# A change to a kernel

A Trainium2 kernel in raw Bass. Each change is traced through the code before it is run; then its result is given, and at the end why.

## The inputs

From the reference program:

~~~python
D_MODEL = 1024
BATCH = 1
SEQ = 1024
DEPTH = 1
DEC_BATCH = 1
DEC_SEQ = 64
PAST_LEN = 2048
CHUNK = 64
Q_BLOCK = 128
EPS = 1e-6
NEG_INF = -1e30
SSM_WIDTH = D_MODEL // 2
SSM_GROUP = 16
SSM_GROUPS = SSM_WIDTH // SSM_GROUP
SSM_STATE = 64
DT_MIN = 0.001
DT_MAX = 0.1
N_HEADS = 8
HEAD_DIM = 64
ATTN_WIDTH = N_HEADS * HEAD_DIM
IDX_HEADS = 8
IDX_DIM = 32
IDX_WEIGHT_SCALE = (IDX_HEADS * IDX_DIM) ** -0.5
TOPK_MAX = 256
N_GROUPS = 4
EXPERTS_PER_GROUP = 4
N_EXPERTS = N_GROUPS * EXPERTS_PER_GROUP
EXPERT_DIM = 256
TOP_K_IN_GROUP = 2
IN_SPLITS = (SSM_WIDTH, ATTN_WIDTH, HEAD_DIM, HEAD_DIM, IDX_HEADS * IDX_DIM, IDX_DIM, IDX_HEADS, D_MODEL, D_MODEL)
IN_WIDTH = sum(IN_SPLITS)
IN_OFFSETS = tuple(int(o) for o in np.cumsum(IN_SPLITS)[:-1])
kernel_name = 'chunk_causal_s5_dsa_hmoe_step'
~~~

The reference program's inputs, by name, type and shape:

~~~text
x_prompt: float32 [1, 1024, 1024]
x_sample: float32 [1, 64, 1024]
cache_k: float32 [1, 1, 2048, 64]
cache_v: float32 [1, 1, 2048, 64]
cache_kidx: float32 [1, 1, 2048, 32]
state_ssm_re: float32 [1, 1, 32, 64]
state_ssm_im: float32 [1, 1, 32, 64]
c_prompt: float32 [1, 1024]
c_sample: float32 [1, 1024]
w_ada: float32 [1, 1024, 6144]
b_ada: float32 [1, 6144]
w_in: float32 [1, 1024, 3496]
ssm_a_re: float32 [1, 32, 64]
ssm_a_im: float32 [1, 32, 64]
ssm_log_dt: float32 [1, 32]
ssm_b_re: float32 [1, 32, 64, 16]
ssm_b_im: float32 [1, 32, 64, 16]
ssm_c_re: float32 [1, 32, 16, 64]
ssm_c_im: float32 [1, 32, 16, 64]
ssm_d: float32 [1, 512]
w_glu: float32 [1, 512, 2048]
q_gain: float32 [1, 64]
k_gain: float32 [1, 64]
kidx_gain: float32 [1, 32]
w_attn_out: float32 [1, 512, 1024]
w_out: float32 [1, 1024, 1024]
w_route_group: float32 [1, 1024, 4]
b_route_group: float32 [1, 4]
w_route_expert: float32 [1, 1024, 16]
b_route_expert: float32 [1, 16]
w_gate: float32 [1, 16, 1024, 256]
w_up: float32 [1, 16, 1024, 256]
w_down: float32 [1, 16, 256, 1024]
~~~

## The kernel

This version passes the check below. Parts that the changes do not touch are left out, as marked.

~~~python
import math
from contextlib import ExitStack
import concourse.bass as bass
from concourse import mybir
F32 = mybir.dt.float32
BF16 = mybir.dt.bfloat16
I32 = mybir.dt.int32
U32 = mybir.dt.uint32
ALU = mybir.AluOpType
ACT = mybir.ActivationFunctionType
AX = mybir.AxisListType
P = 128
D = 1024
KD = D // P
SEQ, DEC = 1024, 64
NT = SEQ + DEC
PT = SEQ // P
TILES = PT + 1
PAST = 2048
CB = PAST // P
# ... lines 21 to 23 left out
H, HD = 8, 64
IH, ID = 8, 32
TOPK = 256
G, ST, J = 32, 64, 16
PAIR = G // 2
T = 8
NCH = SEQ // T
SCH = DEC // T
# ... lines 32 to 38 left out
RW = OFF_GA - OFF_R
# ... lines 40 to 45 left out
        self.engine, self.sem, self.n = engine, sem, 0
# ... lines 47 to 56 left out
        def _(pool):
            step = Chain(pool, made)
            step(nc.gpsimd.memset(m.ident[:, :], 0.0))
            step(nc.gpsimd.affine_select(out=m.ident[:, :], in_=m.ident[:, :], compare_op=ALU.not_equal,
                                         fill=1.0, base=0, pattern=[[-1, P]], channel_multiplier=1))
            nc.gpsimd.memset(m.ones[:, :], 1.0)
            step(nc.gpsimd.memset(m.tri[:, :], 1.0))
            step(nc.gpsimd.affine_select(out=m.tri[:, :], in_=m.tri[:, :], compare_op=ALU.is_gt,
                                         fill=0.0, base=0, pattern=[[1, P]], channel_multiplier=-1))
def adaln_and_norm(nc, m, A):
    with ExitStack() as ctx:
        sb = lambda name, shape: ctx.enter_context(nc.sbuf_tensor(name, shape, F32))
# ... lines 69 to 82 left out
        c_in, c_t, c_s, ps, rowc, colt, colc = (m.sem("ad_" + k) for k in (
            "c_loaded", "c_transposed", "c_silu", "psum_ready", "rows_copied", "columns_transposed", "columns_copied"))
        sq, dv, sr, xnr, tr, evd, eva = (m.sem("n1_" + k) for k in (
            "sumsq", "dve_chain", "root", "xn_ready", "transposed", "evacuated_by_dve", "evacuated_by_act"))
        wsrc = A.w_ada.rearrange("(k p) n -> p k n", p=P)
        with nc.Block() as block:
            @block.sync
            def _(sp):
                def load_x(t):
                    src = A.x_prompt[0, t * P:(t + 1) * P, :] if t < PT else A.x_sample[0, :, :]
                    sp.dma_start(x[0:rows_of(t), t, :], src).then_inc(x_in[t], 16)
# ... lines 94 to 109 left out
            def _(pe):
                pe.wait_ge(c_in, 48)
                nc.tensor.transpose(m.ps[:, 7, 0:2 * KD], c16[:, :], m.ident[0:2 * KD, 0:2 * KD]).then_inc(c_t, 1)
# ... lines 113 to 123 left out
                for t in range(TILES):
# ... lines 125 to 134 left out
                    i.then_inc(tr, 1)
            @block.scalar
            def _(act):
# ... lines 138 to 151 left out
                for t in range(TILES):
                    r, s = rows_of(t), int(t == PT)
                    act.wait_ge(tr, t + 1)
# ... lines 155 to 159 left out
            def _(dve):
# ... lines 161 to 177 left out
                for t in range(TILES):
                    r, s = rows_of(t), int(t == PT)
                    dve.wait_ge(tr, t + 1)
# ... lines 181 to 184 left out
def bc(ap, axis, n):
    shape = list(ap.shape)
    return ap.unsqueeze(axis).broadcast_to(shape[:axis] + [n] + shape[axis:])
def project(nc, m, A, O):
    with ExitStack() as ctx:
        sb = lambda name, shape: ctx.enter_context(nc.sbuf_tensor(name, shape, F32))
# ... lines 191 to 195 left out
        kk = sb("pj_kk", [P, 2, 2, HD])
        ki4 = sb("pj_ki4", [P, 2, 4, ID])
# ... lines 198 to 202 left out
        qr, tokr, sqr, msr, rtr = (m.sem("pj_" + n) for n in ("qr_psum", "tok_copied", "squared", "mean", "root"))
        nr, tr, ev, chain = (m.sem("pj_" + n) for n in ("normalised", "transposed", "evacuated", "dve_chain"))
# ... lines 205 to 208 left out
        with nc.Block() as block:
            @block.sync
            def _(sp):
                sp.dma_start(gk[:, :], A.k_gain.broadcast_to([P, HD])).then_inc(gl, 16)
                sp.dma_start(gki[:, :], A.kidx_gain.broadcast_to([P, ID])).then_inc(gl, 16)
                sp.dma_start(gqr[:, :], A.q_gain.broadcast_to([2, HD])).then_inc(gl, 16)
                for t in range(TILES):
# ... lines 216 to 221 left out
                    sp.dma_start(vo, tok[0:r, t % 2, V0:V0 + HD]).then_inc(vst[t % 2], 16)
                    sp.wait_ge(nr, t + 1)
                    sp.dma_start(ko, kk[0:r, t % 2, 0, :]).then_inc(kst[t % 2], 16)
                    sp.dma_start(kio, ki4[0:r, t % 2, 0, :]).then_inc(kst[t % 2], 16)
                sp.wait_ge(ev, TILES)
# ... lines 227 to 235 left out
            def _(pe):
                def transposes(t):
                    r = rows_of(t)
                    pe.wait_ge(nr, t + 1)
                    if t:
                        pe.wait_ge(ev, t)
                    for j in range(8):
                        src = (qn[0:r, t % 2, j * P:(j + 1) * P] if j < 4 else
# ... lines 244 to 246 left out
                    i.then_inc(tr, 1)
                pe.wait_ge(gl, 48)
                nc.tensor.transpose(m.ps[0:HD, 7, 0:2], gqr[:, :], m.ident[0:2, 0:2]).then_inc(gqt, 1)
                pe.wait_ge(gqe, 1)
                pe.wait_ge(wl, 48)
                for t in range(TILES):
# ... lines 253 to 261 left out
                    i.then_inc(qr, 1)
# ... lines 263 to 272 left out
            def _(act):
                act.wait_ge(gqt, 1)
                nc.scalar.copy(gq[0:HD, :], m.ps[0:HD, 7, 0:1])
                nc.scalar.copy(gq[HD:P, :], m.ps[0:HD, 7, 1:2]).then_inc(gqe, 1)
                for t in range(TILES):
                    r = rows_of(t)
                    act.wait_ge(qr, t + 1)
                    if t >= 2:
                        act.wait_ge(nr, t - 1)
                        act.wait_ge(vst[t % 2], 16 * (t // 2))
                        act.wait_ge(tr, t - 1)
# ... lines 284 to 286 left out
                    nc.scalar.copy(tok[0:r, t % 2, 512:TW], m.ps[0:r, b + 1, 0:RW]).then_inc(tokr, 1)
# ... lines 288 to 295 left out
                    src = m.ps[0:r, 4 + t % 2, :]
                    if t < T:
                        i = nc.scalar.copy(m.u[:, :, t, :], src.rearrange("c (g j) -> c g j", j=J))
                    else:
                        i = nc.scalar.copy(m.us[:, :], src)
                    i.then_inc(ue, 1)
            @block.vector
            def _(dve):
                step = Chain(dve, chain)
                def evacuate(t):
                    r = rows_of(t)
                    sl = slice(t * P, t * P + r)
                    dve.wait_ge(tr, t + 1)
# ... lines 309 to 312 left out
                    nc.vector.tensor_copy(m.kT[:, sl], b[:, 2, 0:r])
                    nc.vector.tensor_copy(m.kiT[:, sl], b[:, 3, 0:r]).then_inc(ev, 1)
                dve.wait_ge(gl, 48)
                dve.wait_ge(gqe, 1)
                for t in range(TILES):
# ... lines 318 to 320 left out
                    nc.vector.tensor_reduce(ss[:, 0:9], sq[0:r, 0:576].rearrange("p (h d) -> p h d", d=HD), AX.X, ALU.add)
# ... lines 322 to 324 left out
                    nc.vector.tensor_scalar(ms[:, 0:9], ss[:, 0:9], 1.0 / HD, EPS, ALU.mult, ALU.add)
                    nc.vector.tensor_scalar(ms[:, 9:10], ss[:, 9:10], 1.0 / ID, EPS, ALU.mult, ALU.add).then_inc(msr, 1)
                    dve.wait_ge(rtr, t + 1)
                    step(nc.vector.reciprocal(rs, rt))
                    if t >= 2:
                        dve.wait_ge(tr, t - 1)
                        dve.wait_ge(kst[t % 2], 32 * (t // 2))
                    row = tok[0:r, t % 2, :]
                    nc.vector.tensor_tensor(qn[0:r, t % 2, :].rearrange("p (h d) -> p h d", d=HD),
                                            row[:, 0:512].rearrange("p (h d) -> p h d", d=HD),
                                            bc(rs[:, 0:8], 2, HD), ALU.mult)
                    nc.vector.scalar_tensor_tensor(kk[0:r, t % 2, :, :], bc(row[:, K0:K0 + HD], 1, 2), rs[:, 8:9],
                                                   bc(gk[0:r, :], 1, 2), ALU.mult, ALU.mult)
                    nc.vector.scalar_tensor_tensor(ki4[0:r, t % 2, :, :], bc(row[:, KI0:KI0 + ID], 1, 4), rs[:, 9:10],
                                                   bc(gki[0:r, :], 1, 4), ALU.mult, ALU.mult)
                    nc.vector.tensor_scalar(m.wi[0:r, t, :], row[:, WI0:WI0 + IH], (IH * ID) ** -0.5, None, ALU.mult)
                    vd = m.v[:, t, :] if t < PT else m.vs[0:DEC, CB, :]
                    nc.vector.tensor_copy(vd, row[:, V0:V0 + HD]).then_inc(nr, 1)
# ... lines 343 to 398 stand in the diff
ROUND = 1.5 * 2.0 ** 23
PI_BELOW = 3.1415925
class ComplexSteps:
    def __init__(self, nc, step):
        self.nc, self.step = nc, step
    def mul(self, out_re, out_im, a_re, a_im, b_re, b_im, tmp, negate_im=False):
        v, step = self.nc.vector, self.step
        step(v.tensor_tensor(tmp, a_re, b_re, ALU.mult))
        step(v.tensor_tensor(out_re, a_im, b_im, ALU.mult))
        step(v.tensor_tensor(out_re, tmp, out_re, ALU.subtract))
        step(v.tensor_tensor(tmp, a_re, b_im, ALU.mult))
        step(v.tensor_tensor(out_im, a_im, b_re, ALU.mult))
# ... lines 411 to 413 left out
def ssm_parameters(nc, m, A):
# ... lines 415 to 417 left out
    with ExitStack() as ctx:
        sb = lambda name, shape: ctx.enter_context(nc.sbuf_tensor(name, shape, F32))
# ... lines 420 to 428 left out
        idle = m.zT[:, :, :].rearrange("p a n -> p (a n)")
        wt = idle[:, 0:2 * PAIR * P].rearrange("p (c q t j) -> p c q t j", c=2, q=PAIR, t=T)
        tmp = sb("sp_tmp", [P, PAIR * NCH // 2])
        ksb = m.kernel_rows = idle[0:J, 0:G * P].rearrange("j (g n) -> j g n", g=G)
        dd = m.tokqi[0:J, :, :].rearrange("j a n -> j (a n)").rearrange("j (g i) -> j g i", g=G)
        ld, lc = m.sem("sp_loaded"), m.sem("sp_c_loaded")
        ldp, chain, tr, trd = m.sem("sp_dt_rows"), m.sem("sp_dve_chain"), m.sem("sp_transposed"), m.sem("sp_copied")
# ... lines 436 to 438 left out
        arow = idle[0:2, G * P:G * P + AC]
# ... lines 440 to 447 left out
        def load_c(engine, j):
            a = (A.ssm_c_re, A.ssm_c_im)[j]
            for q in range(PAIR):
                dst = cin[J * (q % 8):J * (q % 8 + 1), j, q // 8, :].rearrange("j (g p) -> j g p", g=2)
                engine.dma_start(dst, a[2 * q:2 * q + 2].rearrange("g j p -> j g p")).then_inc(lc if j == 0 else lc1, 16)
# ... lines 453 to 456 left out
        with nc.Block() as block:
            @block.sync
            def _(sp):
                for j, a in enumerate((A.ssm_a_re, A.ssm_a_im)):
                    sp.dma_start(rows[:, j, :], a.rearrange("(q g) p -> q (g p)", g=2)).then_inc(ld, 16)
                for j, a in enumerate((A.state_ssm_re, A.state_ssm_im)):
                    sp.dma_start(rows[:, 2 + j, :], a[0].rearrange("(q g) p -> q (g p)", g=2)).then_inc(ld, 16)
                sp.dma_start(ldt[:, :], A.ssm_log_dt.rearrange("(q g) -> q g", g=2)).then_inc(ld, 16)
                for j, a in enumerate((A.ssm_b_re, A.ssm_b_im)):
                    sp.dma_start(b[:, j, :, :], a.rearrange("(q g) p j -> (g p) q j", g=2)).then_inc(lc, 16)
                load_c(sp, 0)
                sp.dma_start(dd[:, :, :].rearrange("j g i -> j (g i)"),
                             A.ssm_d.rearrange("(o n) -> o n", o=1).broadcast_to([J, 512])).then_inc(lc, 16)
                for i in range(2, len(ada)):
                    sp.wait_ge(aps, i - 1)
                    load_mod_weights(sp, i)
            @block.gpsimd
            def _(pool):
                load_c(nc.gpsimd, 1)
                nc.gpsimd.memset(m.M[:, :, :], 0.0).then_inc(mz, 1)
            @block.tensor
            def _(pe):
# ... lines 479 to 503 left out
                i.then_inc(tr, 1)
# ... lines 505 to 509 left out
                i.then_inc(tr, 1)
# ... lines 511 to 531 left out
            def _(act):
# ... lines 533 to 544 left out
                for i, j in enumerate(ada):
# ... lines 546 to 548 left out
                    nc.scalar.copy(arow, m.ps[0:2, 6 + i % 2, 0:AC]).then_inc(aev, 1)
# ... lines 550 to 553 left out
            def _(dve):
# ... lines 555 to 557 left out
                dve.wait_ge(ld, 80)
                v.tensor_copy(rows[:, 4, :].rearrange("q (g p) -> q g p", g=2), bc(ldt[:, :], 2, ST)).then_inc(ldp, 1)
                dve.wait_ge(tr, 1)
# ... lines 561 to 613 left out
                dve.wait_ge(tr, 2)
# ... lines 615 to 651 left out
def ssm_scan(nc, m, A, O):
    GQ, PQ = G // 4, PAIR // 4
    with ExitStack() as ctx:
        sb = lambda name, shape: ctx.enter_context(nc.sbuf_tensor(name, shape, F32))
# ... lines 656 to 665 left out
        usl, m.zst = ([m.sem(f"sc_{n}{i}") for i in range(2)] for n in ("us_loaded", "z_stored"))
        m.fst, mst = m.sem("sc_last_stored"), m.sem("sc_m_stored")
        zst, fst, yst = m.zst, m.fst, m.us[:, 0:2 * P].rearrange("p (b n) -> p b n", b=2)
        up, ue, zp, chain, hr, yp, ye, ypt, zte, fin, fp, fe, zero = (m.sem("sc_" + n) for n in (
# ... lines 670 to 678 left out
        with nc.Block() as block:
            @block.sync
            def _(sp):
                def store_z(q):
                    sp.wait_ge(zte, q + 1)
                    dst = m.z_dram.rearrange("(c t) n -> c t n", t=T)
                    for g in range(GQ):
                        at = (GQ // 2 * (g % 2) + g // 2) * SCH
                        sp.dma_start(dst[:, :, q * P + g * J:q * P + (g + 1) * J],
                                     yst[at:at + SCH, q % 2, :].rearrange("c (t i) -> c t i", i=J)).then_inc(zst[q % 2], 16)
# ... lines 689 to 698 left out
                for j, o in enumerate((O.ssm_re_prompt, O.ssm_im_prompt, O.ssm_re_sample, O.ssm_im_sample)):
                    sp.dma_start(o[0, 0].rearrange("(q g) p -> q (g p)", g=2), lastT[:, j, :]).then_inc(fst, 16)
            @block.gpsimd
            def _(pool):
                for q in range(4):
                    load_us(nc.gpsimd, 1, q)
            @block.tensor
            def _(pe):
                def inputs(q):
                    if q:
                        pe.wait_ge(zc, q)
                    for g in range(GQ):
                        src = m.u[:, GQ * q + g, :, :].rearrange("c t j -> c (t j)")
# ... lines 712 to 726 left out
                    i.then_inc(zp, 1)
# ... lines 728 to 766 left out
            def _(act):
# ... lines 768 to 776 left out
                for q in range(4):
# ... lines 778 to 786 left out
                    if q >= 2:
                        act.wait_ge(zst[q % 2], 16 * GQ)
                    nc.scalar.copy(yst[:, q % 2, :], m.ps[0:GQ * SCH, 5, 0:P]).then_inc(zte, 1)
# ... lines 790 to 792 left out
            def _(dve):
# ... lines 794 to 799 left out
                for q in range(4):
                    dve.wait_ge(zp, q + 1)
                    zr, zi, tr, ti = (z[:, j, :, :] for j in range(4))
# ... lines 803 to 809 left out
                    step(v.tensor_tensor(tr, zr, rc, ALU.mult))
                    step(v.tensor_tensor(ti, zi, rs, ALU.mult))
                    step(v.tensor_tensor(tr, tr, ti, ALU.add))
# ... lines 813 to 817 left out
                    step(v.tensor_tensor_scan(flat(zr), dec, flat(tr), 0.0, ALU.mult, ALU.add))
# ... lines 819 to 830 left out
                dve.wait_ge(hr, 4)
                v.tensor_copy(last[:, :, 0:1], last[:, :, 0:1]).then_inc(fin, 1)
                dve.wait_ge(fp, 1)
                v.tensor_copy(lastT[:, :, :].rearrange("q a n -> q (a n)"), m.ps[0:PAIR, 7, :]).then_inc(fe, 1)
SEL = range(2, PT)
SC_COL = {t: P * sum(j + 1 for j in range(2, t)) for t in SEL}
SC_SAMPLE = P * sum(j + 1 for j in SEL)
SC_W = SC_SAMPLE + PAST + DEC
MK_COL = {t: P * sum(j + 1 for j in range(t)) for t in range(PT)}
MK_SAMPLE = P * sum(j + 1 for j in range(PT))
MK_W = MK_SAMPLE + PAST + DEC
def keys_of(t):
# ... lines 843 to 850 stand in the diff
        sb = lambda name, shape: ctx.enter_context(nc.sbuf_tensor(name, shape, F32))
        relu = sb("ix_relu", [P, 4, 1024])
        qz = sb("ix_q", [P, 2, IH, P])
        qs = sb("ix_q_sample", [P, IH // 2, P])
        ws = sb("ix_w_sample", [P, IH // 2])
# ... lines 856 to 868 stand in the diff
                nc.gpsimd.memset(qs[:, :, :], 0.0)
# ... lines 870 to 876 stand in the diff
                        if t == PT:
                            j = nc.gpsimd.tensor_copy(qs[rows, x, :].rearrange("p (a n) -> p a n", a=2), m.qiT[rows, :, SEQ:NT])
                        else:
                            j = nc.gpsimd.tensor_copy(qz[rows, i % 2, x:IH:4, :], m.qiT[rows, :, t * P:(t + 1) * P])
# ... lines 881 to 887 stand in the diff
                        pe.wait_ge(rl, n - 3)
                    src, q = (m.kiTs, qs[:, h, :]) if t == PT else (m.kiT, qz[:, i % 2, h, :])
                    for c, (k, x) in enumerate(pieces(w, 512)):
                        j = nc.tensor.matmul(m.ps[:, 2 * (n % 4) + c, 0:x], q, src[:, k0 + k:k0 + k + x], start=True, stop=True)
                    j.then_inc(ps, 1)
# ... lines 893 to 898 stand in the diff
                    src = m.ps[:, 2 * (n % 4):2 * (n % 4) + 2, :].rearrange("p b n -> p (b n)")
# ... lines 900 to 907 stand in the diff
                    dve.wait_ge(rl, n + 1)
                    if h == 0:
                        i = nc.vector.tensor_scalar(sc, relu[:, n % 4, 0:w], wt, None, ALU.mult)
                    else:
                        i = nc.vector.scalar_tensor_tensor(sc, relu[:, n % 4, 0:w], wt, sc, ALU.mult, ALU.add)
                    i.then_inc(acc, 1)
                    dve.wait_ge(acc, n + 1)
                    if t < PT and h == IH - 1:
                        nc.vector.memset(m.sc[0:DEC, c + w - DEC:c + w], NEG)
                dve.wait_ge(ol, 16)
                total = m.sc[0:DEC, SC_SAMPLE:SC_SAMPLE + PAST + DEC]
                nc.vector.tensor_tensor(total, total, other[:, :], ALU.add)
SPANS = ((0, 512), (512, 512), (1024, DEC))
def select_keys_and_gates(nc, m, A):
# ... lines 922 to 925 left out
    parts = ((GB, 0, KD, kp(A.w_in), OFF_GB, m.hT), (GA, 8, KD, kp(A.w_in), OFF_GA, m.hT),
             (GG, 16, 4, kp(A.w_glu), D, m.zT), (GV, 20, 4, kp(A.w_glu), 0, m.zT))
    NL = len(SEL) + 1
    lists = [(P, SC_COL[t], P * (t + 1), MK_COL[t]) for t in SEL] + [(DEC, SC_SAMPLE, PAST + DEC, MK_SAMPLE)]
    with ExitStack() as ctx:
        sb = lambda name, shape, dt=F32: ctx.enter_context(nc.sbuf_tensor(name, shape, dt))
# ... lines 932 to 938 left out
        hits = sb("tk_hits", [P, PAST + DEC], BF16)
        eq = sb("tk_eq", [P, PAST + DEC])
        pre = sb("tk_pre", [P, PAST + DEC])
# ... lines 942 to 945 left out
        gb = sb("gt_sig_b", [P, 2, NT])
        left = m.qiT
        chain, loop, done, dup = m.sem("tk_chain"), m.sem("tk_loop"), m.sem("tk_mask_ready"), m.sem("tk_mask_copied")
        wl, st = ([m.sem(f"gt_{n}{i}") for i in range(2)] for n in ("w_loaded", "stored"))
        ql = m.sem("gt_q_loaded")
        ps, ev, pc = m.sem("gt_psum"), m.sem("gt_from_psum"), m.sem("gt_pool_chain")
        with nc.Block() as block:
            @block.sync
            def _(sp):
                def load(c):
                    for _, at, n, src, off, _ in parts:
                        sp.dma_start(w[:, c % NB, at:at + n, :], src[:, :, off + c * P:off + (c + 1) * P]).then_inc(wl[c % NB], 16)
# ... lines 958 to 960 left out
                for c in range(KD):
# ... lines 962 to 964 left out
                    sp.wait_ge(ev, 12 * (c + 1))
# ... lines 966 to 969 left out
                sp.dma_start(m.mask[DEC:P, MK_SAMPLE:MK_W], m.mask[0:DEC, MK_SAMPLE:MK_W]).then_inc(dup, 16)
                sp.wait_ge(dup, 16)
# ... lines 972 to 975 left out
            def _(pe):
                for u, (c, lo, n) in enumerate(units):
                    if u % 3 == 0:
                        pe.wait_ge(wl[c % NB], 64 * (c // NB + 1))
                    for j, at, nk, _, _, rhs in parts:
                        seq = 4 * u + j
                        if seq >= 8:
                            pe.wait_ge(ev, seq - 7)
                        for k in range(nk):
                            i = nc.tensor.matmul(m.ps[:, seq % 8, 0:n], w[:, c % NB, at + k, :], rhs[:, k, lo:lo + n],
                                                 start=k == 0, stop=k == nk - 1)
                        i.then_inc(ps, 1)
            @block.scalar
            def _(act):
                for u, (c, lo, n) in enumerate(units):
                    if u % 3 == 0 and c >= 2:
                        act.wait_ge(st[c % 2], 32 * (c // 2))
                    if u >= 2:
                        act.wait_ge(pc, 2 * (u - 1))
                    for j, dst in ((GB, gb[:, c % 2, lo:lo + n]), (GA, sga[:, u % 2, 0:n]), (GG, sgg[:, u % 2, 0:n])):
                        act.wait_ge(ps, 4 * u + j + 1)
                        nc.scalar.activation(dst, m.ps[:, (4 * u + j) % 8, 0:n], ACT.Sigmoid).then_inc(ev, 1)
                    act.wait_ge(ps, 4 * u + GV + 1)
                    nc.scalar.copy(gv[:, u % 2, 0:n], m.ps[:, (4 * u + GV) % 8, 0:n]).then_inc(ev, 1)
            @block.gpsimd
            def _(pool):
                step = Chain(pool, pc)
                for u, (c, lo, n) in enumerate(units):
                    pool.wait_ge(ev, 4 * u + 4)
                    if u % 3 == 0 and c >= 2:
                        pool.wait_ge(st[c % 2], 32 * (c // 2))
                    step(nc.gpsimd.tensor_tensor(gv[:, u % 2, 0:n], gv[:, u % 2, 0:n], sgg[:, u % 2, 0:n], ALU.mult))
                    step(nc.gpsimd.tensor_tensor(left[:, c % 2, lo:lo + n], gv[:, u % 2, 0:n], sga[:, u % 2, 0:n], ALU.mult))
            @block.vector
            def _(dve):
# ... lines 1011 to 1023 left out
                STEPS = NL + 4
                with dve.Fori(0, 31) as i:
                    at = STEPS * i
                    v.tensor_tensor(cand[:, :], thr[:, :], bit[:, :].broadcast_to([P, NL]), ALU.bitwise_or).then_inc(loop, 1)
                    dve.wait_ge(loop, at + 1)
                    for j in range(NL):
                        r = lists[j][0]
                        count(j, cand[0:r, j:j + 1].bitcast(F32)).then_inc(loop, 1)
                        dve.wait_ge(loop, at + 2 + j)
                    v.scalar_tensor_tensor(take[:, :], cnt[:, :], TOPK - 0.5, neg[:, :], ALU.is_ge, ALU.not_equal).then_inc(loop, 1)
                    dve.wait_ge(loop, at + STEPS - 2)
                    v.tensor_scalar(bit[:, :], bit[:, :], 1, None, ALU.logical_shift_right).then_inc(loop, 1)
                    v.copy_predicated(thr[:, :], take[:, :], cand[:, :]).then_inc(loop, 1)
                    dve.wait_ge(loop, at + STEPS)
# ... lines 1038 to 1056 left out
def attention(nc, m, A):
    order = range(PT, -1, -1)
# ... lines 1059 to 1067 left out
    with ExitStack() as ctx:
        sb = lambda name, shape, dt=F32: ctx.enter_context(nc.sbuf_tensor(name, shape, dt))
# ... lines 1070 to 1082 left out
        with nc.Block() as block:
            @block.tensor
            def _(pe):
# ... lines 1086 to 1109 left out
                def values(u):
# ... lines 1111 to 1114 left out
                    src = m.v if t < PT else m.vs
# ... lines 1116 to 1144 left out
            def _(dve):
                v = nc.vector
                def normalise(p):
# ... lines 1148 to 1153 left out
                    dst = os_[:, :, :] if order[p] == PT else o[:, p % 2, :].rearrange("p (h d) -> p h d", d=HD)
                    v.tensor_tensor(dst, m.ps[:, 6, 0:n * HD].rearrange("p (h d) -> p h d", d=HD),
                                    bc(rs[:, a:a + n], 2, HD), ALU.mult).then_inc(oc, 1)
# ... lines 1157 to 1163 left out
                for x in range(2):
                    half = slice(HD * x, HD * (x + 1))
                    v.tensor_copy(qb[half, :, DEC * x:DEC * (x + 1)], m.attnT[half, :, SEQ:NT]).then_inc(qz, 1)
                v.memset(sm[:, :], 0.0).then_inc(qz, 1)
                for u, (p, t, h) in enumerate(units):
# ... lines 1169 to 1171 left out
                    for c, (k0, w) in enumerate(chunks[u]):
                        n = c_at[u] + c
                        dve.wait_ge(sp_, n + 1)
                        src = m.ps[:, 2 * (n % 2):2 * (n % 2) + 2, :].rearrange("p b n -> p (b n)")[:, 0:w]
# ... lines 1176 to 1212 left out
            def _(sp):
                def load_next():
                    wo = A.w_out.rearrange("(k p) n -> p k n", p=P)
                    for k in range(KD):
                        sp.dma_start(m.wout[:, k, :], wo[:, k, :]).then_inc(wol, 16)
                    load_mod_rows(m, sp, m.modA, (2, 4), wol)
                sp.wait_ge(oc, 1)
                dst = o[0:DEC, 0, :].rearrange("p (j x d) -> p j x d", j=4, x=2)
                for x in range(2):
                    sp.dma_start(dst[:, :, x, :], os_[DEC * x:DEC * (x + 1), :, :]).then_inc(osm, 16)
                load_next()
                sp.wait_ge(osm, 32)
                sp.wait_ge(wol, 16 * KD + 64)
# ... lines 1226 to 1229 left out
        sb = lambda name, shape: ctx.enter_context(nc.sbuf_tensor(name, shape, F32))
# ... lines 1231 to 1234 left out
        ps, dv, mbl = m.sem("mg_psum"), m.sem("mg_dve_chain"), m.sem("mg_mod_loaded")
        with nc.Block() as block:
            @block.sync
            def _(sp):
                sp.dma_start(w[:, :, :], A.w_attn_out.rearrange("(k p) n -> p k n", p=P)).then_inc(wl, 16)
                for c in range(KD):
                    if c >= NB:
                        sp.wait_ge(dv, 6 * (c - NB + 1))
                    sp.dma_start(gb[:, c % NB, :], m.gb_dram[:, c, :]).then_inc(gl[c % NB], 16)
                    sp.dma_start(m.mergedT[:, c, :], m.left_dram[:, c, :]).then_inc(gl[c % NB], 16)
                load_mod_rows(m, sp, m.shift2, (3,), mbl)
                sp.wait_ge(mbl, 32)
            @block.tensor
            def _(pe):
                pe.wait_ge(wl, 16)
                for u, (c, lo, n) in enumerate(units):
                    if u >= 8:
                        pe.wait_ge(dv, 2 * (u - 8) + 1)
                    for k in range(4):
                        i = nc.tensor.matmul(m.ps[:, u % 8, 0:n], w[:, k, c * P:(c + 1) * P], m.attnT[:, k, lo:lo + n],
                                             start=k == 0, stop=k == 3)
                    i.then_inc(ps, 1)
            @block.vector
            def _(dve):
                step = Chain(dve, dv)
                v = nc.vector
                for u, (c, lo, n) in enumerate(units):
                    t, out = tt[:, u % 2, 0:n], m.mergedT[:, c, lo:lo + n]
                    if u % 3 == 0:
                        dve.wait_ge(gl[c % NB], 32 * (c // NB + 1))
                    dve.wait_ge(ps, u + 1)
                    step(v.tensor_tensor(t, m.ps[:, u % 8, 0:n], gb[:, c % NB, lo:lo + n], ALU.mult))
                    step(v.tensor_tensor(out, t, out, ALU.add))
def load_mod_rows(m, engine, dst, first, sem):
    for i, j in enumerate(first):
        for s in range(2):
            engine.dma_start(dst[:, i, s, :], m.mod_dram[s:s + 1, j * D:(j + 1) * D].broadcast_to([P, D])).then_inc(sem, 16)
def output_projection(nc, m, A):
    with ExitStack() as ctx:
        sb = lambda name, shape: ctx.enter_context(nc.sbuf_tensor(name, shape, F32))
# ... lines 1275 to 1283 left out
        pm, dm, pa, sqr, msr, rtr, rcp, hm, hr, tp, te, rp, re, one = (m.sem("op_" + n) for n in (
            "psum", "gated", "x1_ready", "squared", "mean", "root", "recip", "h2_scaled", "h2_ready",
            "transposed", "h2T_ready", "router_psum", "logits", "scale_ready"))
# ... lines 1287 to 1290 left out
        with nc.Block() as block:
            @block.sync
            def _(sp):
                sp.dma_start(wr[:, :, 0:NG], A.w_route_group.rearrange("(k p) n -> p k n", p=P)).then_inc(wl, 16)
                sp.dma_start(wr[:, :, NG:], A.w_route_expert.rearrange("(k p) n -> p k n", p=P)).then_inc(wl, 16)
                for t in range(TILES + 1):
                    if t < TILES:
# ... lines 1298 to 1300 left out
                        src = A.x_prompt[0, t * P:(t + 1) * P, :] if t < PT else A.x_sample[0, :, :]
                        sp.dma_start(x[0:r, t % 2, :], src).then_inc(xl[t % 2], 16)
# ... lines 1303 to 1352 left out
            def _(pool):
                for t in range(TILES):
                    r = rows_of(t)
                    pool.wait_ge(dm, t + 1)
                    pool.wait_ge(xl[t % 2], 16 * (t // 2 + 1))
                    nc.gpsimd.tensor_tensor(xa[0:r, t % 2, :], xa[0:r, t % 2, :], x[0:r, t % 2, :], ALU.add).then_inc(pa, 1)
                    pool.wait_ge(hm, t + 1)
                    nc.gpsimd.tensor_tensor(h2[0:r, t % 2, :], h2[0:r, t % 2, :], sh2[0:r, int(t == PT), :],
                                            ALU.add).then_inc(hr, 1)
            @block.scalar
            def _(act):
                for t in range(TILES):
                    r = rows_of(t)
                    act.wait_ge(pa, t + 1)
                    if t:
                        act.wait_ge(sqr, t)
                    nc.scalar.activation(sq[0:r, :], xa[0:r, t % 2, :], ACT.Square, accum_out=st[0:r, t, 0:1]).then_inc(sqr, 1)
                    act.wait_ge(msr, t + 1)
                    nc.scalar.activation(st[0:r, t, 2:3], st[0:r, t, 1:2], ACT.Sqrt).then_inc(rtr, 1)
                    act.wait_ge(tp, t + 1)
                    if t >= 2:
                        act.wait_ge(rp, t - 1)
                    nc.scalar.copy(h2T[:, t % 2, :, 0:r].rearrange("p (b k) r -> p b k r", b=2),
                                   m.ps[:, 4:6, :].rearrange("p b (k r) -> p b k r", r=P)[:, :, :, 0:r]).then_inc(te, 1)
# ... lines 1377 to 1411 left out
def routing(nc, m, A):
    LT = MAXT + 3
    with ExitStack() as ctx:
        sb = lambda name, shape, dt=F32: ctx.enter_context(nc.sbuf_tensor(name, shape, dt))
# ... lines 1416 to 1431 left out
        bl, io, chain, ex1, ex2, ea, mr, pp, zs, sr, sct, rl, rf, rp = (m.sem("rt_" + n) for n in (
# ... lines 1433 to 1437 left out
        with nc.Block() as block:
            @block.sync
            def _(sp):
                sp.dma_start(bias[:, 0:NG], A.b_route_group.broadcast_to([P, NG])).then_inc(bl, 16)
                sp.dma_start(bias[:, NG:], A.b_route_expert.broadcast_to([P, NE])).then_inc(bl, 16)
                sp.wait_ge(io, 3)
                sp.dma_start(m.tok_dram.rearrange("(a p) o -> a (p o)", p=P), spare[:, :]).then_inc(zs, 16)
                sp.wait_ge(sct, 16 * 2 * TILES)
                sp.dma_start(rows[:, :], m.tok_dram.rearrange("(a p) o -> a (p o)", p=P)).then_inc(rl, 16)
            @block.gpsimd
            def _(pool):
                nc.gpsimd.iota(iota[:, :], [[1, LT]], base=0, channel_multiplier=0).then_inc(io, 1)
                nc.gpsimd.iota(tok[:, :, :], [[NT, 2], [P, TILES]], base=0, channel_multiplier=1).then_inc(io, 1)
                nc.gpsimd.iota(spare[:, :], [[1, P]], base=2 * NT, channel_multiplier=P).then_inc(io, 1)
                pool.wait_ge(io, 3)
                pool.wait_ge(zs, 16)
                pool.wait_ge(sr, 1)
                for t in range(TILES):
                    r = rows_of(t)
                    for c in range(2):
                        nc.gpsimd.indirect_dma_start(
                            out=m.tok_dram, out_offset=bass.IndirectOffsetOnAxis(ap=m.slot[0:r, c, t:t + 1], axis=0),
                            in_=tok[0:r, c, t:t + 1], in_offset=None).then_inc(sct, 16)
            @block.scalar
            def _(act):
                act.wait_ge(ex1, 1)
                nc.scalar.activation(e1, gl, ACT.Exp).then_inc(ea, 1)
                act.wait_ge(ex2, 1)
                nc.scalar.activation(aa, dd, ACT.Exp).then_inc(ea, 1)
            @block.tensor
            def _(pe):
                pe.wait_ge(mr, 1)
                mm = s16[:, 2].rearrange("p t g j -> p (t g j)")
                nc.tensor.matmul(m.ps[:, 0, 0:TILES * NE], m.tri[:, :], mm, start=True, stop=True)
                nc.tensor.matmul(m.ps[:, 1, 0:TILES * NE], m.ones[:, :], mm, start=True, stop=True).then_inc(pp, 1)
                pe.wait_ge(rf, 1)
                nc.tensor.transpose(m.ps[:, 2, 0:MAXT * 2], rowsf[:, :], m.ident[0:MAXT * 2, 0:MAXT * 2]).then_inc(rp, 1)
            @block.vector
            def _(dve):
# ... lines 1477 to 1491 left out
                tt(gl, groups, bc(gm, 2, 4), ALU.subtract).then_inc(ex1, 1)
# ... lines 1493 to 1515 left out
                count, tiles, done, start = (ex[:, j, :] for j in range(4))
# ... lines 1517 to 1543 left out
                dve.wait_ge(rl, 16)
# ... lines 1545 to 1553 left out
def experts(nc, m, A):
    PAIRS = (-(-2 * NT // SLOTS) + 1) // 2, MAXT // 2
    with ExitStack() as ctx:
        sb = lambda name, shape, dt=F32: ctx.enter_context(nc.sbuf_tensor(name, shape, dt))
# ... lines 1558 to 1580 left out
        def run(engine, body, before=None, after=None):
# ... lines 1582 to 1595 left out
        with nc.Block() as block:
            @block.sync
            def _(sp):
                def load(parts, sem, i, b, used=None, count=0):
                    e = sp.value_load(m.tile_expert[0:1, bass.ds(2 * i + b, 1)], min_val=0, max_val=NE - 1)
                    wait(sp, used, count)
                    for dst, src in parts:
                        sp.dma_start(dst[:, b, :, :], src[bass.ds(e, 1), :, :].rearrange("o (k p) n -> p (o k) n", p=P)) \
                            .then_inc(sem[b], 16)
                gate_up, down = ((wg, A.w_gate), (wu, A.w_up)), ((wd, A.w_down),)
                def body(i):
                    for b in range(2):
                        n = 2 * i + b
                        load(gate_up, gul, i + 1, b, gp, 2 * n + 2)
                        load(down, wdl, i + b, 1 - b, dn, 4 * n)
                run(sp, body, lambda: (load(gate_up, gul, 0, 0), load(gate_up, gul, 0, 1), load(down, wdl, 0, 0)))
# ... lines 1612 to 1692 left out
            def _(act):
                def xts(i, b, f):
                    act.wait_ge(tp, 4 * (2 * i + b) + 2 * f + 2)
                    nc.scalar.copy(xT[:, b, 4 * f + 2:4 * f + 4, :].rearrange("p k n -> p (k n)"), m.ps[:, 1, :]).then_inc(xea, 1)
# ... lines 1697 to 1701 left out
                def rows(i, b):
                    n = 2 * i + b
                    wait(act, ys[b], 32 * i)
                    for c in range(2):
                        act.wait_ge(dn, 4 * n + c + 1)
                        nc.scalar.copy(yo[:, b, 0, 512 * c:512 * (c + 1)], m.ps[:, 4 + c, :]).then_inc(yea, 1)
# ... lines 1708 to 1741 left out
def combine(nc, m, A, O):
    with ExitStack() as ctx:
        sb = lambda name, shape: ctx.enter_context(nc.sbuf_tensor(name, shape, F32))
# ... lines 1745 to 1750 left out
        with nc.Block() as block:
            @block.vector
            def _(dve):
                step = Chain(dve, chain)
                v = nc.vector
                for t in range(TILES):
                    r, b = rows_of(t), t % NB
                    dve.wait_ge(yl[b], 32 * (t // NB + 1))
                    y1, y2, dst = y[0:r, b, 0, :], y[0:r, b, 1, :], o[0:r, b, :]
# ... lines 1760 to 1765 left out
                    v.tensor_tensor(dst, y1, x1[0:r, b, :], ALU.add).then_inc(orr, 1)
            @block.sync
            def _(sp):
                for t in range(TILES + 1):
                    if t < TILES:
# ... lines 1771 to 1773 left out
                        for c in range(2):
                            sp.dma_start(y[0:r, b, c, :], m.y_dram[c * NT + t * P:c * NT + t * P + r, :]).then_inc(yl[b], 16)
                        sp.dma_start(x1[0:r, b, :], m.x1_dram[t * P:t * P + r, :]).then_inc(xl[b], 16)
                    if t:
                        u = t - 1
                        sp.wait_ge(orr, u + 1)
                        dst = O.y_prompt[0, u * P:(u + 1) * P, :] if u < PT else O.y_sample[0, :, :]
                        sp.dma_start(dst, o[0:rows_of(u), u % NB, :]).then_inc(os_[u % NB], 16)
                for i in range(NB):
                    sp.wait_ge(os_[i], 16 * ((TILES - i + NB - 1) // NB))
def fresh_semaphores(nc, m):
    nc.clear_and_free_semaphores(m.sems)
    nc.all_engine_barrier()
    m.sems = []
# ... lines 1788 to 1790 left out
def program(nc, A, O, stop=99):
    ctx = ExitStack()
    m = Mem()
    m.sems = []
    m.sem = lambda name: new_semaphore(nc, m, name)
    with ctx:
        def sb(name, shape, dt=F32):
            return ctx.enter_context(nc.sbuf_tensor(name, shape, dt))
        m.ps = ctx.enter_context(nc.psum_tensor("ps", [P, 8, 512], F32))
        m.ident = sb("ident", [P, P])
# ... lines 1801 to 1804 left out
        m.hT = sb("hT", [P, KD, NT])
        constants(nc, m, A)
        m.pj_loaded = m.sem("pj_weights_loaded")
        m.q_dram = nc.dram_tensor("q_dram", [P, 4, NT], F32, kind="Internal").ap()
        m.qiT = sb("qiT", [P, 2, NT])
        m.kT = sb("kT", [P, NT])
        m.kiT = sb("kiT", [P, NT])
        m.v = sb("v", [P, PT, HD])
        m.vs = sb("vs", [P, CB + 1, HD])
        m.wi = sb("wi", [P, TILES, IH])
        m.tokqi = sb("tokqi", [P, 2, IH * ID])
        m.zT = sb("zT", [P, 4, NT])
        m.x1_dram = nc.dram_tensor("x1_dram", [NT, D], F32, kind="Internal").ap()
        m.h2_dram = nc.dram_tensor("h2_dram", [NT, D], F32, kind="Internal").ap()
        m.y_dram = nc.dram_tensor("y_dram", [2 * NT + MAXT * SLOTS, D], F32, kind="Internal").ap()
        m.tok_dram = nc.dram_tensor("tok_dram", [MAXT * SLOTS, 1], I32, kind="Internal").ap()
        m.gb_dram = nc.dram_tensor("gate_b_dram", [P, KD, NT], F32, kind="Internal").ap()
        m.left_dram = nc.dram_tensor("merge_left_dram", [P, KD, NT], F32, kind="Internal").ap()
        m.z_dram = nc.dram_tensor("z_dram", [DEC, 512], F32, kind="Internal").ap()
        m.us_dram = nc.dram_tensor("us_dram", [DEC, 512], F32, kind="Internal").ap()
        with nc.sbuf_tensor("u", [P, G, T, J], F32) as m.u, nc.sbuf_tensor("us", [DEC, 512], F32) as m.us:
            with nc.sbuf_tensor("qT", [P, 4, NT], F32) as m.qT, nc.sbuf_tensor("pj_w", [P, KD, 1024 + RW], F32) as m.pj_w:
# ... lines 1827 to 1830 left out
            with ExitStack() as ssm:
                ssb = lambda name, shape: ssm.enter_context(nc.sbuf_tensor(name, shape, F32))
                m.M = ssb("M", [P, G, P])
                m.V = ssb("V", [P, 2, PAIR, T + 1, J])
                m.W = ssb("W", [P, 2, PAIR, P])
                m.rot = ssb("rot", [P, 2, PAIR, COLS])
                m.decay = ssb("decay", [P, PAIR, COLS])
                m.r8 = ssb("r8", [P, PAIR])
                m.h0 = ssb("h0", [P, 2, PAIR])
                ssm_parameters(nc, m, A)
                ssm_scan(nc, m, A, O)
        if stop <= 3: return
        m.attnT = sb("attnT", [P, 4, NT])
        with ExitStack() as at:
            asb = lambda name, shape, dt=F32: at.enter_context(nc.sbuf_tensor(name, shape, dt))
            m.mask = asb("mask", [P, MK_W], BF16)
# ... lines 1847 to 1855 stand in the diff
            m.wout = flat(m.hT)[:, 0:KD * D].rearrange("p (k n) -> p k n", k=KD)
            m.modA = flat(m.zT)[:, 0:4 * D].rearrange("p (a s n) -> p a s n", a=2, s=2)
            attention(nc, m, A)
        fresh_semaphores(nc, m)
        if stop <= 5: return
        m.logits = sb("logits", [P, TILES, NG + NE])
        m.gate2 = flat(m.attnT)[:, 0:2 * D].rearrange("p (a s n) -> p a s n", a=1, s=2)
        with nc.sbuf_tensor("mergedT", [P, KD, NT], F32) as m.mergedT, nc.sbuf_tensor("shift2", [P, 1, 2, D], F32) as m.shift2:
            merge(nc, m, A)
            if stop <= 6: return
            output_projection(nc, m, A)
        if stop <= 7: return
# ... lines 1868 to 1877 left out
_INS = ['x_prompt', 'x_sample', 'cache_k', 'cache_v', 'cache_kidx', 'state_ssm_re', 'state_ssm_im',
# ... lines 1879 to 1883 left out
_OUTS = [('y_prompt', (1, SEQ, D)), ('y_sample', (1, DEC, D)),
         ('k_prompt', (1, 1, SEQ, HD)), ('v_prompt', (1, 1, SEQ, HD)), ('kidx_prompt', (1, 1, SEQ, ID)),
         ('ssm_re_prompt', (1, 1, G, ST)), ('ssm_im_prompt', (1, 1, G, ST)),
         ('k_sample', (1, 1, DEC, HD)), ('v_sample', (1, 1, DEC, HD)), ('kidx_sample', (1, 1, DEC, ID)),
         ('ssm_re_sample', (1, 1, G, ST)), ('ssm_im_sample', (1, 1, G, ST))]
# ... lines 1889 to 1902 left out
    for name, shape in _OUTS:
# ... lines 1904 to 1907 left out
~~~

## The check

Each version is built for the chip and then run in the instruction-level simulator with its race detector on. The run must end, and the outputs must be finite and agree with the reference within bounds. A version can fail by a data race, a semaphore race, a deadlock, NaN or inf, wrong values, a read of memory that it has not written, or a refusal by the build. The simulator fills memory that was never written with NaN and refuses most reads of bytes that still belong to an earlier tile. The race detector takes semaphore waits and drains, with what follows from them, as order. Queue order serves between TensorE's matmuls and transposes, except in the row-tile case below; on another engine it does not order a compute instruction's write after an earlier compute instruction's read, whatever the distance. It also counts as data races, when nothing orders them, two engines on one PSUM bank and 32-partition quadrant, reads included; two matmuls from different row tiles of one tiling mode into one bank and quadrant; and two Pool instructions in which different Q7 cores both read or both write the same 16 partitions, the cores being counted from each operand's start partition. A wait on an engine's compute instruction covers its earlier compute instructions. Most reads of SBUF or PSUM bytes last written under another tensor's name are refused, padding included.

## Change 1, to the kernel above

~~~diff
--- before.py
+++ after.py
@@ -343,56 +343,6 @@
                     if t:
                         evacuate(t - 1)
                 evacuate(PT)
-def cache_keys(nc, m, A):
-    with ExitStack() as ctx:
-        sb = lambda name, shape: ctx.enter_context(nc.sbuf_tensor(name, shape, F32))
-        ck = sb("ck_k", [P, CB, HD])
-        cki = sb("ck_ki", [P, CB, ID])
-        kk = sb("ck_kk", [P, CB, 2, HD])
-        ki4 = sb("ck_ki4", [P, CB, 4, ID])
-        zs = sb("ck_z", [DEC, 512])
-        ld, dup, tr, ev, zl, zp, ze = (m.sem("ck_" + n) for n in (
-            "loaded", "repeated", "transposed", "evacuated", "z_loaded", "z_transposed", "z_copied"))
-        with nc.Block() as block:
-            @block.sync
-            def _(sp):
-                sp.dma_start(ck[:, :, :], A.cache_k[0].rearrange("(b p) d -> p b d", p=P)).then_inc(ld, 16)
-                sp.dma_start(cki[:, :, :], A.cache_kidx[0].rearrange("(b p) d -> p b d", p=P)).then_inc(ld, 16)
-                sp.dma_start(m.vs[:, 0:CB, :], A.cache_v[0].rearrange("(b p) d -> p b d", p=P)).then_inc(ld, 16)
-                for i in range(2):
-                    sp.wait_ge(m.zst[i], 16 * 2 * (G // 4))
-                sp.dma_start(zs[:, :], m.z_dram).then_inc(zl, 16)
-                sp.wait_ge(m.fst, 64)
-            @block.vector
-            def _(dve):
-                dve.wait_ge(ld, 48)
-                nc.vector.tensor_copy(m.kTs[:, PAST:], m.kT[:, SEQ:NT])
-                nc.vector.tensor_copy(m.kiTs[:, PAST:], m.kiT[:, SEQ:NT])
-                nc.vector.tensor_copy(kk[:, :, :, :], bc(ck[:, :, :], 2, 2))
-                nc.vector.tensor_copy(ki4[:, :, :, :], bc(cki[:, :, :], 2, 4)).then_inc(dup, 1)
-                for g in range(2 * CB // 4):
-                    dve.wait_ge(tr, g + 1)
-                    dst = (m.kTs, m.kiTs)[g // 4][:, (g % 4) * 512:(g % 4 + 1) * 512]
-                    nc.vector.tensor_copy(dst, m.ps[:, g % 4, :]).then_inc(ev, 1)
-            @block.scalar
-            def _(act):
-                act.wait_ge(zp, 1)
-                nc.scalar.copy(m.zT[:, :, SEQ:NT], m.ps[:, 4, 0:4 * DEC].rearrange("p (q n) -> p q n", q=4)).then_inc(ze, 1)
-            @block.tensor
-            def _(pe):
-                pe.wait_ge(dup, 1)
-                for g in range(2 * CB // 4):
-                    if g >= 4:
-                        pe.wait_ge(ev, g - 3)
-                    for j in range(4):
-                        b = (g % 4) * 4 + j
-                        src = (kk, ki4)[g // 4][:, b, :, :].rearrange("p a d -> p (a d)")
-                        i = nc.tensor.transpose(m.ps[:, g % 4, j * P:(j + 1) * P], src, m.ident[:, :])
-                    i.then_inc(tr, 1)
-                pe.wait_ge(zl, 16)
-                for q in range(4):
-                    i = nc.tensor.transpose(m.ps[:, 4, q * DEC:(q + 1) * DEC], zs[:, q * P:(q + 1) * P], m.ident[0:DEC, 0:DEC])
-                i.then_inc(zp, 1)
 TWO_PI_HI = 6.28125
 TWO_PI_MID = 0.0019350051879882812
 TWO_PI_LO = 2 * math.pi - TWO_PI_HI - TWO_PI_MID
@@ -843,8 +793,10 @@
     return (P * (t + 1), MK_COL[t]) if t < PT else (PAST + DEC, MK_SAMPLE)
 def pieces(n, size=1024):
     return [(k, min(size, n - k)) for k in range(0, n, size)]
-def index_scores(nc, m):
-    tiles = [PT] + list(SEL)
+def index_scores(nc, m, A):
+    order = list(SEL)[::-1]
+    at = len(order) // 2
+    tiles = order[:at] + [PT] + order[at:]
     units = [(i, t, k, w) for i, t in enumerate(tiles) for k, w in pieces(PAST + DEC if t == PT else P * (t + 1))]
     steps = [(i, t, k, w, h) for i, t, k, w in units for h in range(IH // 2 if t == PT else IH)]
     with ExitStack() as ctx:
@@ -856,13 +808,27 @@
         other = sb("ix_other_half", [DEC, PAST + DEC])
         ps, rl, acc, qr, zero, wsl, ol = (m.sem("ix_" + n) for n in (
             "psum", "relu", "added", "queries_ready", "zeroed", "w_sample_loaded", "other_loaded"))
+        ck = sb("ck_k", [P, CB, HD])
+        cki = sb("ck_ki", [P, CB, ID])
+        kk = sb("ck_kk", [P, CB, 2, HD])
+        ki4 = sb("ck_ki4", [P, CB, 4, ID])
+        zs = sb("ck_z", [DEC, 512])
+        ld, dup, tr, ev, zl, zp, ze, kd = (m.sem("ck_" + n) for n in (
+            "loaded", "repeated", "transposed", "evacuated", "z_loaded", "z_transposed", "z_copied", "new_keys"))
         before = [next(n for n, s in enumerate(steps) if s[0] == i) for i in range(len(tiles))]
         with nc.Block() as block:
             @block.sync
             def _(sp):
+                sp.dma_start(ck[:, :, :], A.cache_k[0].rearrange("(b p) d -> p b d", p=P)).then_inc(ld, 16)
+                sp.dma_start(cki[:, :, :], A.cache_kidx[0].rearrange("(b p) d -> p b d", p=P)).then_inc(ld, 16)
+                sp.dma_start(m.vs[:, 0:CB, :], A.cache_v[0].rearrange("(b p) d -> p b d", p=P)).then_inc(ld, 16)
+                for i in range(2):
+                    sp.wait_ge(m.zst[i], 16 * 2 * (G // 4))
+                sp.dma_start(zs[:, :], m.z_dram).then_inc(zl, 16)
+                sp.wait_ge(m.fst, 64)
                 for x in range(2):
                     sp.dma_start(ws[DEC * x:DEC * (x + 1), :], m.wi[0:DEC, PT, IH // 2 * x:IH // 2 * (x + 1)]).then_inc(wsl, 16)
-                sp.wait_ge(acc, before[1])
+                sp.wait_ge(acc, before[at + 1])
                 sp.dma_start(other[:, :], m.sc[DEC:P, SC_SAMPLE:SC_SAMPLE + PAST + DEC]).then_inc(ol, 16)
             @block.gpsimd
             def _(pool):
@@ -870,7 +836,14 @@
                 nc.gpsimd.memset(qz[:, :, :, :], 0.0).then_inc(zero, 1)
                 pool.wait_ge(zero, 1)
                 for i, t in enumerate(tiles):
-                    if i >= 3:
+                    if i == 2:
+                        pool.wait_ge(ld, 48)
+                        pool.wait_ge(qr, 2)
+                        nc.gpsimd.tensor_copy(kk[:, :, :, :], bc(ck[:, :, :], 2, 2)).then_inc(dup, 1)
+                        pool.wait_ge(dup, 1)
+                        nc.gpsimd.tensor_copy(ki4[:, :, :, :], bc(cki[:, :, :], 2, 4)).then_inc(dup, 1)
+                        pool.wait_ge(dup, 2)
+                    if i >= 2:
                         pool.wait_ge(ps, before[i - 1])
                     for x in range(4):
                         rows = slice(ID * x, ID * (x + 1))
@@ -881,7 +854,27 @@
                     j.then_inc(qr, 1)
             @block.tensor
             def _(pe):
+                def cached_keys():
+                    pe.wait_ge(dup, 2)
+                    for g in range(2 * CB // 4):
+                        if g >= 4:
+                            pe.wait_ge(ev, g - 3)
+                        for j in range(4):
+                            b = (g % 4) * 4 + j
+                            src = (kk, ki4)[g // 4][:, b, :, :].rearrange("p a d -> p (a d)")
+                            i = nc.tensor.transpose(m.ps[:, g % 4, j * P:(j + 1) * P], src, m.ident[:, :])
+                        i.then_inc(tr, 1)
+                    pe.wait_ge(zl, 16)
+                    for q in range(4):
+                        i = nc.tensor.transpose(m.ps[:, 4, q * DEC:(q + 1) * DEC], zs[:, q * P:(q + 1) * P], m.ident[0:DEC, 0:DEC])
+                    i.then_inc(zp, 1)
                 for n, (i, t, k0, w, h) in enumerate(steps):
+                    if n == before[at]:
+                        pe.wait_ge(rl, n)
+                        cached_keys()
+                        pe.wait_ge(ev, 2 * CB // 4)
+                        pe.wait_ge(ze, 1)
+                        pe.wait_ge(kd, 1)
                     if n in before:
                         pe.wait_ge(qr, i + 1)
                     if n >= 4:
@@ -893,6 +886,9 @@
             @block.scalar
             def _(act):
                 for n, (_, _, _, w, _) in enumerate(steps):
+                    if n == before[at]:
+                        act.wait_ge(zp, 1)
+                        nc.scalar.copy(m.zT[:, :, SEQ:NT], m.ps[:, 4, 0:4 * DEC].rearrange("p (q n) -> p q n", q=4)).then_inc(ze, 1)
                     act.wait_ge(ps, n + 1)
                     if n >= 4:
                         act.wait_ge(acc, n - 3)
@@ -900,8 +896,15 @@
                     nc.scalar.activation(relu[:, n % 4, 0:w], src[:, 0:w], ACT.Relu).then_inc(rl, 1)
             @block.vector
             def _(dve):
-                dve.wait_ge(wsl, 32)
+                nc.vector.tensor_copy(m.kTs[:, PAST:], m.kT[:, SEQ:NT])
+                nc.vector.tensor_copy(m.kiTs[:, PAST:], m.kiT[:, SEQ:NT]).then_inc(kd, 1)
                 for n, (_, t, k0, w, h) in enumerate(steps):
+                    if n == before[at]:
+                        for g in range(2 * CB // 4):
+                            dve.wait_ge(tr, g + 1)
+                            dst = (m.kTs, m.kiTs)[g // 4][:, (g % 4) * 512:(g % 4 + 1) * 512]
+                            nc.vector.tensor_copy(dst, m.ps[:, g % 4, :]).then_inc(ev, 1)
+                        dve.wait_ge(wsl, 32)
                     c = (SC_COL[t] if t < PT else SC_SAMPLE) + k0
                     sc = m.sc[:, c:c + w]
                     wt = m.wi[:, t, h:h + 1] if t < PT else ws[:, h:h + 1]
@@ -1847,9 +1850,8 @@
             m.kTs = asb("kTs", [P, PAST + DEC])
             with nc.sbuf_tensor("sc", [P, SC_W], F32) as m.sc:
                 with nc.sbuf_tensor("kiTs", [P, PAST + DEC], F32) as m.kiTs:
-                    cache_keys(nc, m, A)
-                    fresh_semaphores(nc, m)
-                    index_scores(nc, m)
+                    index_scores(nc, m, A)
+                fresh_semaphores(nc, m)
                 select_keys_and_gates(nc, m, A)
                 if stop == 4: return
             flat = lambda a: a[:, :, :].rearrange("p k n -> p (k n)")
~~~

### Trace

1. Hunks in order.
   - `cache_keys` is removed, with its block, its `ck_` semaphores and its waits on `m.zst`, `m.fst`, `ld`, `tr`, `ev`, `zp`.
   - `index_scores` takes `A`, and the sample tile moves to the middle of `tiles`.
   - The five `ck_` tensors and eight semaphores (`kd` is new) join it.
   - SP gains the cache loads and waits. Its `acc` wait becomes `before[at + 1]`.
   - Pool makes `kk` and `ki4` at i == 2. Its slot guard starts at i >= 2.
   - PE gains `cached_keys()` (banks 0 to 4) at `before[at]`.
   - ACT copies bank 4 to `m.zT` there.
   - DVE copies the new keys first and evacuates banks 0 to 3 at `before[at]`. The `wsl` wait moves there.
   - One `fresh_semaphores` now follows `index_scores`, outside `kiTs`.

2. Numbers. SEL is 2..7, so `order` is 7,6,5,4,3,2, `at` is 3 and `tiles` is 7,6,5,8,4,3,2. Prompt tiles give 8 steps each (at most 1024 keys, one piece). The sample has three pieces (1024, 1024, 64) of 4 heads, 12 steps. `before` = [0,8,16,24,36,44,52], 60 steps in all.

3. Does the Pool rewrite a `qz` slot still being read? i=2 writes slot 0 after `ps` >= 8, when tile 0's matmuls are complete. i=3 writes only `qs`, used by nothing earlier. i=4 writes slot 0 after `ps` >= 24, past tile 2's steps 16..23. i=5 writes slot 1 after `ps` >= 36, past tile 1. i=6 writes slot 0 after `ps` >= 44, past tile 4. The changed bound `i >= 2` is exactly what three prompt tiles at the front require.

4. Could Pool cores clash around the new copies? The `qz` copies start at partitions 0, 32, 64, 96, so their cores differ from those of a 128-partition copy. `pool.wait_ge(qr, 2)` stands before `kk`, `dup` 1 before `ki4`, and `dup` 2 before the tile 2 copies. Each transition has a wait. The operands are SBUF, legal for this engine, and `ld` >= 48 (three loads of 16) covers `ck` and `cki`. Every partition and element of both is loaded: 16 blocks of 128 rows.

5. PSUM at n = 24. PE runs `pe.wait_ge(rl, n)`, so ReLUs 0..23 have read every bank. Group g=0 writes bank 0, g=3 bank 3. g=4 waits `ev` >= 1 and reuses bank 0; g=7 waits `ev` >= 4. DVE reads bank g%4 after `tr` >= g+1. Bank 4 is written by the `zs` transposes, and ACT reads it after `zp`. PE then waits `ev` >= 8, `ze` >= 1 and `kd` >= 1 before the first sample matmul into bank 0. No bank and quadrant meets two engines.

6. Deadlock? DVE reaches its n=24 block after steps 0..23, which need only `rl` 24. ACT blocks on `zp` after ReLU 23, and that ReLU needs `ps` >= 24 and `acc` >= 20. PE needs `dup` 2, which needs `ld` and `qr` 2, and `zl`, which needs the earlier scan's `zst` at 128 each. The scan issues 8 stores for each of two q values per semaphore, 8·16·2 = 256? `GQ` is G//4 = 8, so the amount is 8·16·2 = 256, and the wait `16 * 2 * (G // 4)` is also 256. The 128 is corrected and the counts match. Pool i=3 needs `ps` 16. There is no cycle.

7. Sample data. `m.kiTs[:, 0:2048]` comes from g=4..7 and 2048..2111 from DVE's first copies under `kd`. PE has both before n=24. `qs` rows come with `qr` >= 4. `ws` is read by DVE only from n=24, after `wsl` 32; before that the weights come from `m.wi`, written in the earlier projection. `m.kTs` is complete by block end for attention.

8. SP's `acc` wait is now 36, the end of the sample's 12 steps. `m.sc[DEC:P, SC_SAMPLE:...]` is final then, and the DVE writes for the later tiles 4, 3 and 2 stay below SC_SAMPLE. DVE waits `ol` 16 before the final add. The NEG memset follows `dve.wait_ge(acc, n + 1)`, so it is ordered after its tile's write.

9. Semaphore life. `m.zst` and `m.fst` must survive to SP's waits. No clear comes before `index_scores`, and the clear after it meets no pending DMA increment: `ld`, `zl`, `wsl` and `ol` are all waited full. `select_keys_and_gates` names its own semaphores.

10. Space, in bytes per partition.
    - Persistent: ident, ones and tri 1536, hT 34816, qiT 8704, kT and kiT 8704, v 2048, vs 4352, wi 288, tokqi 2048, zT 17408, together 79904.
    - attnT 17408, mask 13440, kTs 8448, sc 25344 and kiTs 8448 bring 152992.
    - relu 16384, qz 8192, qs 2048, ws 16 and other 8448 bring 188080.
    - ck 4096, cki 2048, kk 8192, ki4 8192 and zs 2048 bring 212656.

    The Trainium skill's SBUF page leaves about 208 KiB, 212992, so 336 remain. Lines 1801 to 1804 hold ones, tri and perhaps small columns. The total is tight but is not shown to exceed the limit.

11. Do early writes land on bytes that scan stores still read? Those stores formerly ended before `index_scores` began. `yst` is a view of `m.us`, at 79904 + 16384 = 96288 up to 98336. That range now lies under attnT (to 97312) and mask (to 110752), which this function never writes. So `z` stores are safe from the early memsets.

12. The same question for `lastT`, read by the `fst` stores. Scan locals lie after M, V, W, rot, decay, r8 and h0, that is somewhere past about 176000. The early memset of `qz` and `qs` reaches 179616, and `ck` to `ki4` occupy 188080 to 210608. None of these waits on `m.fst`; only `other` and `ws` do. If `lastT` sits inside the early memset's range, this is a data race. Its definition is in left-out lines 656 to 665, so the overlap cannot be shown. It stays open.

13. Weighing. Queue, slot, bank and count questions close on printed lines. The riskiest proven access is the transpose into banks 0 to 4 at n = 24, closed by `pe.wait_ge(rl, n)` before and by the `ev` and `ze` waits after. Two risks remain unproven: the in-flight `lastT` store under new tensors (a race) and the 336-byte margin (a refusal). The forecast leans to a pass, with the race as the chief alternative.

Verdict before the run: it passes the check (chance of passing: 60 in 100).

### Result

The version passed the check.

## Why change 1 passed

A near version failed with a data race:

~~~text
RaceCondition: Serialization hazard (Pool instruction with Q7 core 0 reading SBUF partitions 32-47 then Pool instruction with Q7 core 2 reading SBUF partitions 32-47): the earlier instruction is Pool instruction #51 and engine Pool is only synchronized with Pool instructions through #45 when the current instruction issues; two Q7 cores both reading, or both writing, the same 16 SBUF partitions at the same time can corrupt data and hang the Pool engine (seen on trn2 hardware). Make the Pool engine wait for the earlier instruction's completion before it issues the current one.
Earlier instruction:
[cut]
~~~

From that version to this one:

~~~diff
--- before.py
+++ after.py
@@ -839,6 +839,9 @@
                     if i == 2:
                         pool.wait_ge(ld, 48)
-                        nc.gpsimd.tensor_copy(kk[:, :, :, :], bc(ck[:, :, :], 2, 2))
+                        pool.wait_ge(qr, 2)
+                        nc.gpsimd.tensor_copy(kk[:, :, :, :], bc(ck[:, :, :], 2, 2)).then_inc(dup, 1)
+                        pool.wait_ge(dup, 1)
                         nc.gpsimd.tensor_copy(ki4[:, :, :, :], bc(cki[:, :, :], 2, 4)).then_inc(dup, 1)
+                        pool.wait_ge(dup, 2)
                     if i >= 2:
                         pool.wait_ge(ps, before[i - 1])
@@ -853,5 +856,5 @@
             def _(pe):
                 def cached_keys():
-                    pe.wait_ge(dup, 1)
+                    pe.wait_ge(dup, 2)
                     for g in range(2 * CB // 4):
                         if g >= 4:
~~~

The place most easily broken is Pool's move from the query copies to the cache-key copies. In a Pool compute instruction the Q7 cores count from the operand's start partition. A query copy at x = 1 reads `m.qiT[rows, ...]` from partition 32, so core 0 handles 32-47. The copy from `bc(ck[:, :, :], 2, 2)` starts at 0, so core 2 reads 32-47. The GPSIMD page says consecutive Pool instructions are no barrier between cores. The rule against two cores both reading the same 16 partitions comes from the message.

The near version had `pool.wait_ge(ld, 48)` there, which orders DMAs only. Its run stopped on core 0 then core 2 reading 32-47, Pool synchronized only through #45 with #51 outstanding: likely the x = 1 copy of tile index 1 against the `kk` copy. `pool.wait_ge(qr, 2)` closes this, since `qr` is incremented on each tile's last copy and a wait covers earlier ones.

The mirror transition, `ki4` to the next tile's copies, is held by `pool.wait_ge(dup, 2)`; without it alone, not run. The `kk` and `ki4` copies both start at 0, so no two cores meet there. As `dup` now counts two, PE's `pe.wait_ge(dup, 2)` still covers `ki4`. In the kernel before the change these two copies were on the Vector engine, so the hazard did not arise.

On a chip. No chip run of this version is shown, and a pass in the simulator leaves that open.

The trace in hindsight. The forecast was right. Step 4 decided it: it placed `qr` 2 before `kk` and `dup` 2 before the tile 2 copies. One statement there is false: "so their cores differ from those of a 128-partition copy" fails for start 0, where cores 0 and 1 keep partitions 0-31; at starts 32, 64 and 96 they differ. Step 6's 128 was corrected to 256 within the step. Step 12's address of about 176000 rested on `COLS`, whose line is left out. The pass settles its open doubt for the checker: no race on `lastT` was reported. It also settles step 10: 212656 bytes plus anything in the unseen lines fitted. Step 13 named the PSUM transposes as riskiest, not the Pool transition that the near version broke.

To carry over. When full-partition Pool copies are inserted between Pool copies that start at partition 32, 64 or 96, count each operand's Q7 cores from its own start and check for a completion wait on both sides of the insertion.
